# A change to a kernel

A Trainium2 kernel in raw Bass. Each change is traced through the code before it is run; then its result is given, and at the end why.

## The inputs

From the reference program:

~~~python
D_MODEL = 4096
BATCH = 1
SEQ = 256
DEPTH = 1
HEAD_DIM = 128
Q_BLOCK = 128
SUPER_LEN = 1024
ROPE_THETA = 10000.0
NORM_EPS = 1e-6
SB_HEADS = 4
DSA_HEADS = 4
DSA_KV_HEADS = 1
DSA_IDX_HEADS = 4
DSA_IDX_DIM = 64
DSA_TOPK = 256
NSA_HEADS = 4
NSA_KV_HEADS = 1
NSA_CMP_LEN = 32
NSA_CMP_STRIDE = 16
NSA_SLC_LEN = 32
NSA_N_SEL = 8
NSA_WINDOW = 512
NSA_FORCED_SCORE = 1e4
DIL_PATTERNS = ((128, 1), (512, 4), (2048, 16))
DIL_GROUPS = len(DIL_PATTERNS)
DIL_HEADS_PER_GROUP = 2
DIL_MAX_WINDOW = max(w for w, _ in DIL_PATTERNS)
N_BRANCHES = 4
GATE_RANK = 256
PEER_HEADS = 8
PEER_N_KEYS = 64
PEER_EXPERTS = PEER_N_KEYS ** 2
PEER_KEY_DIM = 128
PEER_TOPK = 16
SB_W = SB_HEADS * HEAD_DIM
DSA_Q_W = DSA_HEADS * HEAD_DIM
DSA_KV_W = DSA_KV_HEADS * HEAD_DIM
DSA_IQ_W = DSA_IDX_HEADS * DSA_IDX_DIM
NSA_Q_W = NSA_HEADS * HEAD_DIM
NSA_KV_W = NSA_KV_HEADS * HEAD_DIM
DIL_Q_W = DIL_GROUPS * DIL_HEADS_PER_GROUP * HEAD_DIM
DIL_KV_W = DIL_HEADS_PER_GROUP * HEAD_DIM
def setup_inputs(seed: int = 0) -> dict:
    key = jax.random.key(seed)
    ks = jax.random.split(key, 16)
    def nrm(k, shape, scale):
        return jax.random.normal(k, shape, jnp.float32) * scale
    return {
        'x': nrm(ks[0], (BATCH, SEQ, D_MODEL), 1.0),
        'norm_mix': 1.0 + nrm(ks[1], (DEPTH, D_MODEL), 0.02),
        'w_in': nrm(ks[2], (DEPTH, D_MODEL, IN_WIDTH), D_MODEL ** -0.5),
        'qk_gain': 1.0 + nrm(ks[3], (DEPTH, N_QK_GAINS, HEAD_DIM), 0.02),
        'nsa_pe': nrm(ks[4], (DEPTH, 2, NSA_CMP_LEN, HEAD_DIM), 0.1),
        'nsa_w1': nrm(ks[5], (DEPTH, 2, NSA_CMP_LEN, HEAD_DIM, HEAD_DIM), (NSA_CMP_LEN * HEAD_DIM) ** -0.5),
        'nsa_w2': nrm(ks[6], (DEPTH, 2, HEAD_DIM, HEAD_DIM), HEAD_DIM ** -0.5),
        'gate_down': nrm(ks[7], (DEPTH, D_MODEL, GATE_RANK), D_MODEL ** -0.5),
        'gate_up': nrm(ks[8], (DEPTH, N_BRANCHES, GATE_RANK, D_MODEL), GATE_RANK ** -0.5),
        'w_branch': nrm(ks[9], (DEPTH, BRANCH_WIDTH, D_MODEL), SB_W ** -0.5),
        'w_out': nrm(ks[10], (DEPTH, D_MODEL, D_MODEL), D_MODEL ** -0.5),
        'norm_ffn': 1.0 + nrm(ks[11], (DEPTH, D_MODEL), 0.02),
        'peer_wq': nrm(ks[12], (DEPTH, D_MODEL, PEER_HEADS * PEER_KEY_DIM), D_MODEL ** -0.5),
        'peer_subkeys': nrm(ks[13], (DEPTH, PEER_HEADS, 2, PEER_N_KEYS, PEER_KEY_DIM // 2), (PEER_KEY_DIM // 2) ** -0.5),
        'peer_u': nrm(ks[14], (DEPTH, PEER_EXPERTS, D_MODEL), D_MODEL ** -0.5),
        'peer_v': nrm(ks[15], (DEPTH, PEER_EXPERTS, D_MODEL), (PEER_HEADS * PEER_TOPK) ** -0.5),
    }
def setup_inputs(seed=0):
    import zlib
    import numpy as np
    out = dict(_drawn_inputs(seed))
    spreads = {}
    factors = {'norm_mix': 3.2, 'qk_gain': 8.0, 'nsa_pe': 3.708, 'norm_ffn': 23.199}
    for name, (base, spread) in spreads.items():
        noise = np.random.default_rng([zlib.crc32(name.encode()), seed]).standard_normal(out[name].shape)
        drawn = base * np.exp(spread * noise) if base else spread * noise
        out[name] = __import__('jax').numpy.asarray(drawn.astype(out[name].dtype))
    for name, factor in factors.items():
        out[name] = (out[name] * factor).astype(out[name].dtype)
    return out
~~~

## The kernel

This version passes the check below. Parts that the changes do not touch are left out, as marked.

~~~python
from dataclasses import dataclass
import numpy as np
import concourse.bass as bass
from concourse import mybir
F32 = mybir.dt.float32
F32R = mybir.dt.float32r
BF16 = mybir.dt.bfloat16
U32 = mybir.dt.uint32
ALU = mybir.AluOpType
ACT = mybir.ActivationFunctionType
AX = mybir.AxisListType.X
P = 128
S = 256
NT = S // P
D = 4096
# ... lines 16 to 43 left out
RING = 4
LEAD = RING - 1
CPG = KT // 2
GRP = D // 512
MERGE = ("b", "c", "d", "a")
MIX_K = {"b": 4, "c": 4, "d": 2, "a": 4}
CH_MIX = NG1 * CPG
MIX_CH, _c = {}, CH_MIX
# ... lines 52 to 54 left out
CH_OUT = _c
CH_WQ = CH_OUT + GRP * CPG
CH_U = CH_WQ + 2 * CPG
CH_V = CH_U + GRP * CPG
CH_END = CH_V + GRP * CPG
GN_MIX = NG1
GN_OUT = GN_MIX + 2 * 4 * GRP
GN_WQ = GN_OUT + GRP
GN_U = GN_WQ + 2
GN_V = GN_U + GRP
# ... lines 65 to 71 stand in the diff
    at: int
# ... lines 73 to 89 stand in the diff
    return CH_OUT + (2 * pair.order + i) * CPG + kp
NCMP = (S - 32) // 16 + 1
PH, PK = 8, 16
KB = 1024
NX2 = 24
HOT = 8
ROUNDS = S // HOT
B_READY, C_READY, D_READY, A_READY = 51, 83, 131, 179
NORM_AT = {"b": 52, "c": 91, "d": 132}
NORM_STEP = {"b": 1, "c": 2, "d": 2}
TURNS = [(52, 0, "i", (0,)), (53, 1, "i", (1,)), (54, 2, "i", (2,)),
# ... lines 101 to 104 left out
Z_TURN = 152
# ... lines 106 to 126 left out
UNITS = 4
# ... lines 128 to 152 left out
def build(nc, io):
# ... lines 154 to 189 left out
    def over(name, shape, col):
        first = PJ0 + col * 4 // 512 * 512
# ... lines 192 to 275 left out
    h_rows = at("h_rows", [P, NT, D], F32, PJ0)
    s_raw = at("s_raw", [P, 4, NF, P], F32, PJ0 + 32 * KB)
    s_hi = at("s_hi", [P, 4, NF, P], F32R, MG0)
# ... lines 279 to 311 left out
    bank_free = sems("bank_free0", "bank_free1")
# ... lines 313 to 345 left out
    s_made, s_hi_done, s_lo_done = sems("s_made", "s_hi_done", "s_lo_done")
    t_made, t_hi_done, t_lo_done, t_used = sems("t_made", "t_hi_done", "t_lo_done", "t_used")
    half_done, pure_free, block_free, last_stored = sems("half_done", "pure_free", "block_free", "last_stored")
    left_done, = sems("left_done")
    gates_hi = nc.alloc_semaphore("gates_hi")
    h_stored, h_loaded, gates_put = sems("h_stored", "h_loaded", "gates_put")
    hot_c_ready, hot_q_ready, scattered = sems("hot_c_ready", "hot_q_ready", "scattered")
    wmat_ready, wmat_hi, wmat_lo = sems("wmat_ready", "wmat_hi", "wmat_lo")
# ... lines 354 to 358 left out
            instruction.then_inc(own, 1)
            eng.wait_ge(own, count[0])
        return then
# ... lines 362 to 372 stand in the diff
        return [(out_s_hi[g][:, i, q, :], out_s_lo[g][:, i, q, :]) for i in range(4)]
    def tile_rows(h):
        return slice(h * P, (h + 1) * P)
# ... lines 376 to 387 left out
    def evacuated(eng, group):
        eng.wait_ge(bank_free[group % 2], group // 2 + 1)
        if group:
            eng.wait_ge(bank_free[(group - 1) % 2], (group - 1) // 2 + 1)
# ... lines 392 to 402 left out
    MIX_STORE = {mix_end("a", n) + LEAD + 5 + i: (n, (2 * i, 2 * i + 1)) for n in range(GRP) for i in range(2)}
    MIX_LOAD = {mix_end("a", n) + LEAD + 8: n for n in range(GRP)}
# ... lines 405 to 418 left out
    with nc.Block() as block:
        @block.sync
        def _(sp):
            def load(src, slot, width, used_by=None):
                if used_by is not None:
                    sp.wait_ge(lo_ready, used_by)
                sp.dma_start(w_raw[:, slot, 0:width], src).then_inc(raw_loaded[slot], 16)
            def load_xt(c):
                sp.dma_start(xt_raw[:, 2 * c:2 * c + 2, :], io["xt"][:, 2 * c:2 * c + 2, :]).then_inc(xt_loaded[c], 16)
# ... lines 428 to 433 left out
            def load_in(chunk, g, slot, used_by=None):
                if used_by is not None:
                    sp.wait_ge(lo_ready, used_by)
# ... lines 437 to 448 left out
            for c in range(CPG, 3 * CPG):
                load_in(c, c // CPG, c % RING, c - RING + 1)
                if 0 <= c - CPG - CONST_AT < len(constants):
                    name, t, loaded = constants[c - CPG - CONST_AT]
                    sp.dma_start(t[:], io[name]).then_inc(loaded, 16)
            for g in range(3, NG1):
# ... lines 455 to 457 left out
                if g == 6:
                    sp.wait_ge(cmp_hidden, 4)
                    sp.dma_start(dil[:], io["dil"]).then_inc(dil_loaded, 16)
            def stream(first, last):
                with sp.Fori((first - CH_MIX) // RING, (last - CH_MIX) // RING) as g:
                    for c in range(RING):
                        load(io["stream"][bass.ds(g * RING + c, 1)].rearrange("a p n -> (a p) n"), c, 1024,
                             g * RING + (CH_MIX + c - RING + 1))
            def mix_store(n, parts):
                sp.wait_ge(mix_blocked, n + 1)
                if n >= 2:
                    sp.wait_ge(mix_moved[n % 2], 16 * (n // 2))
                for a in parts:
                    sp.dma_start(mix_d[n % 2][:, :, a].rearrange("b i x -> i b x"), mix_blk[n % 2][32 * a:32 * a + 32])\
                        .then_inc(mix_stored[n % 2], 16)
            def mix_load(n):
                sp.wait_ge(mix_stored[n % 2], 64 * (n // 2 + 1))
                if n >= 2:
                    sp.wait_ge(xt_lo_done, KT + 2 * (n - 1))
                sp.dma_start(mix_t[n % 2][:].rearrange("p a q k h j -> p (a q k h j)"),
                             mix_d[n % 2].rearrange("b i a x -> (b i) (a x)")).then_inc(mix_moved[n % 2], 16)
            first, last = min(MIX_STORE) // RING * RING, -(-(max(MIX_LOAD) + 1) // RING) * RING
            stream(CH_MIX, first)
            last = max(last, OUT_PLAIN)
            for s in range(first, last):
                load(io["stream"][source(s) - CH_MIX], s % RING, 1024, s - RING + 1)
                if s in MIX_STORE:
# ... lines 485 to 491 stand in the diff
                    load(io["stream"][bass.ds(m * (2 * CPG) + place, 1)].rearrange("a p n -> (a p) n"), c % RING, 1024,
# ... lines 493 to 499 stand in the diff
        @block.tensor
        def _(pe):
            def products(parity, chunk, slot, lhs, k0, width, first, last):
                wh = [w_hi[:, slot, j * width:(j + 1) * width] for j in range(2)]
                wl = [w_lo[:, slot, j * width:(j + 1) * width] for j in range(2)]
                o = [acc[:, parity, h, 0:width] for h in range(NT)]
                pe.wait_ge(hi_ready, chunk + 1)
                for j in range(2):
                    for h in range(NT):
                        pe.matmul(o[h], lhs(k0 + j, h)[0], wh[j], start=first and j == 0, stop=False)
                for j in range(2):
                    for h in range(NT):
                        pe.matmul(o[h], lhs(k0 + j, h)[1], wh[j], start=False, stop=False)
                pe.wait_ge(lo_ready, chunk + 1)
                for j in range(2):
                    for h in range(NT):
                        mm = pe.matmul(o[h], lhs(k0 + j, h)[0], wl[j], start=False, stop=last and j == 1)
                mm.then_inc(chunk_used, 1)
# ... lines 518 to 539 left out
            def branch_products(chunk, slot, lhs, k0, first, last, before):
# ... lines 541 to 543 left out
                for h in range(NT):
                    if first and h == 0 and before:
                        pe.wait_ge(term_half, before)
# ... lines 547 to 560 left out
            def xt(k, h):
# ... lines 562 to 568 left out
            def bank(parity, uses):
                if not (isinstance(uses, int) and uses == 0):
                    pe.wait_ge(bank_free[parity], uses)
            def turn(n):
# ... lines 573 to 580 left out
                else:
                    pe.wait_ge(heads_ready, "bcd".index(br) * NT + NT)
                before = [m for m in range(n) if TURNS[m][1] == b]
                if before:
                    pe.wait_ge(turned_copied, before[-1] + 1)
# ... lines 586 to 600 left out
            def turn_z():
                last = max(n for n, t in enumerate(TURNS) if t[0] < Z_TURN)
                pe.wait_ge(turned_copied, last + 1)
# ... lines 604 to 768 left out
            def between(s):
                for n, t in enumerate(TURNS):
                    if t[0] == s:
                        turn(n)
                if s == Z_TURN:
                    turn_z()
                if s in INDEX_AT:
                    index_scores(INDEX_AT.index(s))
                if s in CMP_HID:
                    cmp_hidden_part(CMP_HID.index(s))
                if s == CMP_OUT:
                    cmp_second()
                if s == CMP_OUT + 6:
                    cmp_turn()
                for i, at_slot in enumerate(PASS_AT):
                    if s == at_slot:
                        scores(i)
                    if s == at_slot + 5:
                        turn_probs(i)
                    if s == at_slot + 7:
                        weigh_values(i)
                if s in STICK_Z:
                    stick_z_scores(STICK_Z.index(s))
                if s in STICK_SUM:
                    stick_cumulate(STICK_SUM.index(s))
                if s in STICK_V:
                    stick_values(STICK_V.index(s))
                for n in range(4):
                    if s == CH_WQ + CPG * (n // 2 + 1) + TURN_Q + n % 2:
                        turn_queries(n)
                for n in range(2):
                    if s == CH_WQ + CPG * (n + 1) + SCORE_K:
                        score_keys(n)
                if s == PICKS_TURN:
                    turn_picks()
                if s in ROUND_AT:
                    scatter(ROUND_AT[s])
# ... lines 806 to 815 left out
            for s in range(CH_MIX, CH_OUT):
                b, n, j = mix_place(s)
                before = MERGE.index(b) * GRP + n
# ... lines 819 to 836 left out
            def wait_block(pair, i, h):
                if pair.order > 2:
                    pe.wait_ge(block_free, 4 * (pair.order - 3) + 2 * i + h + 1)
                elif h == 0:
                    bank(pair_bank(pair, i), group_number(pair, i) // 2)
            def fast_products(pair, kp):
                n, a = fast_count(pair, kp), place(pair, kp, 0)
                first, last, opens = kp == pair.fast[0], kp == pair.fast[-1], kp == 0
# ... lines 845 to 848 left out
                def from_t():
                    for d in range(2):
                        pe.wait_ge(t_hi_done, 2 * n + d + 1)
                        pe.wait_ge(t_lo_done, 2 * n + d + 1)
                        if d == 0:
                            thrice(side[:, 1, :], s_tile[0], t, 0, first, last)
                            thrice(side[:, 3, :], s_tile[2], t, 1, first, last)
                        else:
                            thrice(side[:, 2, :], s_tile[1], t, 2, first, last)
                of_ring = ((side[:, 0, :], xt(2 * kp, 0), wa, 0, first), (c11, xt(2 * kp + 1, 0), wa, 1, opens),
# ... lines 859 to 866 left out
                def by_lo(i):
                    o, x, w, j, start = of_ring[i]
                    pe.wait_ge(lo_ready, a + 1 + i // 2)
                    mm = pe.matmul(o, x[0], w[1][j], start=False, stop=last and i == 0)
                    if i:
# ... lines 872 to 878 stand in the diff
                if first:
                    pe.wait_ge(s_lo_done, 12 if pair.order >= 2 else 8)
                by_hi(0)
# ... lines 882 to 891 left out
                thrice(c21, xt(2 * kp + 1, 1), t, 3, opens, False).then_inc(t_used, 1)
            def last_products(slot, kp):
                for side_n in range(2):
                    cols = slice(side_n * 256, side_n * 256 + 256)
                    o = side[:, side_n, 0:256]
                    for j in range(2):
                        wh, wl = (w[:, slot, j * 512:(j + 1) * 512][:, cols] for w in (w_hi, w_lo))
                        xh, xl = xt(2 * kp + j, 1)
# ... lines 900 to 905 left out
            def plain_products(pair, kp, i):
                s = place(pair, kp, i)
                slot, last, opened = s % RING, kp == CPG - 1, pair.fast[0] == 0
# ... lines 909 to 914 stand in the diff
                    products(pair_bank(pair, i), s, slot, xt, 2 * kp, 512, kp == 0, False)
                    return
                pe.wait_ge(hi_ready, s + 1)
                for h in range(NT):
                    if kp == 1 and h == 1:
                        wait_block(pair, 1, 1)
                    if s == CH_END - 1 and h == 1:
                        pe.wait_ge(pure_free, pair.order + 1)
# ... lines 923 to 925 left out
                    for p in range(2):
                        for j in range(2):
                            pe.matmul(o, xt(2 * kp + j, h)[p], w[0][j],
# ... lines 929 to 931 left out
                    for j in range(2):
                        stop = last or (s == CH_END - 3 and h == 1)
                        mm = pe.matmul(o, xt(2 * kp + j, h)[0], w[1][j], start=False, stop=stop and j == 1)
                    if last and h == 0:
                        mm.then_inc(half_done, 1)
                mm.then_inc(chunk_used, 1)
            def pair_products(pair):
                for s in range(pair.at, pair.at + 2 * CPG):
                    kp, i = placed(pair, s)
                    if kp not in pair.fast:
# ... lines 942 to 944 left out
            for pair in OUT_PAIRS:
                pair_products(pair)
            for s in range(OUT_PLAIN, CH_V):
                g, c = (s - CH_OUT) // CPG, (s - CH_OUT) % CPG
                gn = GN_OUT + g
                if c == 0:
                    bank(gn % 2, gn // 2)
                if g == GRP:
# ... lines 953 to 971 stand in the diff
        def _(act):
            then = chain(act, act_chain)
            act.dma_start(g_mix[:], io["g_mix"]).then_inc(g_mix_loaded, 16)
            nc.scalar.preload_act_table(ACT.Sigmoid)
            def hi(chunk, slot, width, m4):
                act.wait_ge(raw_loaded[slot], raw_parts(m4) * 16)
                if not (isinstance(chunk, int) and chunk < RING):
                    act.wait_ge(chunk_used, chunk - (RING - 1))
                nc.scalar.activation(w_hi[:, slot, 0:width], w_raw[:, slot, 0:width], ACT.Copy).then_inc(hi_ready, 1)
            def squares(i, ms):
                h, half = i // 2, slice((i % 2) * 2048, (i % 2) * 2048 + 2048)
                if ms is ms_x:
# ... lines 984 to 992 left out
            def evacuate_in(g):
# ... lines 994 to 1002 left out
                e.then_inc(bank_free[g % 2], 1)
            def copy_turned(n):
# ... lines 1005 to 1008 left out
                nc.scalar.activation(flat(feat[br][:, blocks[0]:blocks[-1] + 1, :]), side[:, b, 0:len(blocks) * S],
                                     ACT.Copy).then_inc(turned_copied, 1)
# ... lines 1011 to 1028 left out
            def cmp_first(k):
# ... lines 1030 to 1033 left out
                nc.scalar.activation(flat(cmp_pc[k % 8][:, 0]), flat(cmp_raw[part]), ACT.Copy).then_inc(cmp_p1, 1)
# ... lines 1035 to 1090 left out
            def gates(s, b, n):
                before = MERGE.index(b) * GRP + n
                act.wait_ge(chunk_used, s - LEAD + 1)
                if before >= 2:
                    act.wait_ge(gate_used, before - 1)
                for h in range(NT):
                    e = nc.scalar.activation(gate[:, n % 2, h, :], acc[:, 1, h, :], ACT.Sigmoid)
                e.then_inc(bank_free[1], 1)
            def mix_hi(n):
                act.wait_ge(mix_moved[n % 2], 16 * (n // 2 + 1))
                for j in range(2):
                    k = 4 * n + 2 * j
                    nc.scalar.activation(
                        xt_hi[:, k:k + 2, :].rearrange("p k (h a j) -> p k h a j", h=NT, a=4),
                        mix_t[n % 2][:, :, j].rearrange("p a k h j -> p k h a j"), ACT.Copy).then_inc(xt_hi_done, 1)
# ... lines 1106 to 1149 left out
            def queries(n):
# ... lines 1151 to 1156 left out
                e.then_inc(bank_free[gn % 2], 1)
# ... lines 1158 to 1161 left out
            def copy_keys(n):
                act.wait_ge(key_scores, n + 1)
                for h in range(NT):
                    nc.scalar.activation(key_s[:, h, 4 * n:4 * n + 4].rearrange("p r i c -> p i r c"),
                                         side[:, 2 * n:2 * n + 2, h * S:(h + 1) * S]
                                         .rearrange("p i (r c) -> p i r c", c=64), ACT.Copy).then_inc(act_copied, 1)
# ... lines 1168 to 1171 left out
            def put_act(g):
                act.wait_ge(chunk_used, CH_U + (g + 1) * CPG)
# ... lines 1174 to 1179 left out
                e.then_inc(bank_free[(GN_U + g) % 2], 1)
# ... lines 1181 to 1186 left out
            def wmat_hi_part(q):
                act.wait_ge(wmat_ready, q + 1)
                nc.scalar.activation(flat(xt_hi[:, 2 * q:2 * q + 2, :]), flat(wmat[:, 2 * q:2 * q + 2, :]), ACT.Copy)\
                    .then_inc(wmat_hi, 1)
            def between(s):
                for half in range(2):
                    if s - half in ROWS_AT:
# ... lines 1194 to 1196 left out
                        act.dma_start(rows[:, i // 2, part], io["x"][:, i // 2, part]).then_inc(rows_loaded[i], 16)
# ... lines 1198 to 1226 left out
                if s in STICK_ABS:
                    stick_scale(STICK_ABS.index(s))
                if s in STICK_EXPS:
                    stick_exps(STICK_EXPS.index(s))
                if s in STICK_EXP:
                    stick_soft_exp(STICK_EXP.index(s))
                if s in STICK_LN:
                    stick_soft_ln(STICK_LN.index(s))
                if s in STICK_HI:
                    stick_out_hi(STICK_HI.index(s))
# ... lines 1237 to 1240 left out
                for n in range(2):
                    if s == CH_WQ + CPG * (n + 1) + LEAD:
                        queries(n)
                    if s == CH_WQ + CPG * (n + 1) + COPY_K:
                        copy_keys(n)
# ... lines 1246 to 1252 stand in the diff
                        if s - end in MOVE_OUT:
                            i = MOVE_OUT.index(s - end)
                            take(n, (2 * i, 2 * i + 1))
                        if s - end == MOVE_IN:
                            bring(n)
                for g in range(2):
                    if s == CH_OUT + OUT_S_AT[g] + 3:
# ... lines 1260 to 1264 left out
                if s == SOFTMAX_AT + 1:
                    picks_exps()
                if s - LEAD - 1 in ROUND_AT:
# ... lines 1268 to 1273 stand in the diff
                if n:
                    act.wait_ge(t_used, n)
                for d in range(2):
                    act.wait_ge(t_made, 2 * n + d + 1)
                    nc.scalar.activation(flat(hi_tile[:, d]), flat(raw[:, d]), ACT.Copy).then_inc(t_hi_done, 1)
            def hi_half(chunk, slot):
# ... lines 1280 to 1298 stand in the diff
                    t_hi_part(pair, kp)
# ... lines 1300 to 1314 stand in the diff
                    if kp in pair.fast:
                        hi_half(s + 1, (s + 1) % RING)
                        t_hi_part(pair, kp)
                    else:
                        hi(s + 1, (s + 1) % RING, 1024, (s + 1) // RING)
        @block.vector
        def _(dve):
# ... lines 1322 to 1329 left out
            def norm_piece(br, i):
                c0, roped_n, normed, spans = HEADS[br]
                h = i % 2 if i < 4 else (i - 4) // 2
                n = "bcd".index(br) * NT + h
# ... lines 1334 to 1497 left out
            def stick_mask(u):
                dve.wait_ge(stick_soft, u + 1)
                dve.wait_ge(stick_loaded, 48)
                sp = heads2(stick_l[u])
                then(nc.vector.scalar_tensor_tensor(out=sp, in0=heads2(stick_z[u]), scalar=0.0, in1=sp,
                                                    op0=ALU.max, op1=ALU.add))
                nc.vector.tensor_tensor(sp, sp, strict2, ALU.mult).then_inc(stick_masked, 1)
# ... lines 1505 to 1520 left out
            def merge(s, b, n):
                before = MERGE.index(b) * GRP + n
                if before == 0:
                    dve.wait_ge(pv_done, len(PASSES))
                dve.wait_ge(bank_free[1], GN_MIX // 2 + before + 1)
                for h in range(NT):
                    if h == 0:
                        dve.wait_ge(branch_half, before + 1)
                    else:
                        dve.wait_ge(chunk_used, s - LEAD + 1)
                    dst = rows[:, h, n * 512:(n + 1) * 512] if b == MERGE[0] else gate[:, n % 2, h, :]
                    nc.vector.tensor_tensor(dst, acc[:, 0, h, :], gate[:, n % 2, h, :], ALU.mult)\
                        .then_inc(term_half if h == 0 else bank_free[0], 1)
                dve.wait_ge(bank_free[0], (GN_MIX + 1) // 2 + before + 1)
# ... lines 1535 to 1553 left out
            def mix_lo(n):
                for j in range(2):
                    k = 4 * n + 2 * j
                    dve.wait_ge(xt_hi_done, KT + 2 * n + j + 1)
                    out, hi = (x[:, k:k + 2, :].rearrange("p k (h a j) -> p k h a j", h=NT, a=4) for x in (xt_lo, xt_hi))
                    nc.vector.tensor_tensor(out, mix_t[n % 2][:, :, j].rearrange("p a k h j -> p k h a j"),
                                            hi.bitcast(F32), ALU.subtract).then_inc(xt_lo_done, 1)
            def h_lo(q):
                dve.wait_ge(xt_hi_done, KT + q + 1)
                k = 2 * (q - KT // 2)
                for j in range(2):
                    for h in range(NT):
                        hi, lo_ = (by_block(x)[:, h] for x in h_tile(k + j))
# ... lines 1567 to 1576 left out
            def block_act(n):
                gn = GN_U + n
                dve.wait_ge(bank_free[gn % 2], gn // 2 + 1)
# ... lines 1580 to 1583 left out
            def add_rows(g, ch0, parity, rows=rows):
                dve.wait_ge(chunk_used, g * CPG + (ch0 + CPG))
                for h in range(NT):
                    dst = rows[:, h, bass.ds(g * 512, 512)]
                    e = nc.vector.tensor_tensor(dst, acc[:, parity, h, :], dst, ALU.add)
                e.then_inc(bank_free[parity], 1)
# ... lines 1590 to 1634 left out
            def place_pairs(h, r0):
                place = pair_i[:, h, r0:r0 + UNITS, :]
# ... lines 1637 to 1738 left out
            def weigh_act(q):
# ... lines 1740 to 1743 left out
                nc.vector.tensor_tensor(w, w, act_t[:, q].rearrange("p a k h j -> p k h a j"), ALU.mult)\
                    .then_inc(wmat_ready, 1)
            def wmat_lo_part(q):
                dve.wait_ge(wmat_hi, q + 1)
                if q == 4:
                    dve.wait_ge(chunk_used, CH_V)
                if q == 12:
                    dve.wait_ge(act_stored, 64 * GRP)
                nc.vector.tensor_tensor(flat(xt_lo[:, 2 * q:2 * q + 2, :]), flat(wmat[:, 2 * q:2 * q + 2, :]),
                                        flat(xt_hi[:, 2 * q:2 * q + 2, :]).bitcast(F32), ALU.subtract)\
                    .then_inc(wmat_lo, 1)
            def between(s):
# ... lines 1756 to 1807 left out
                n, at_slot = divmod(s - CH_U - CPG, CPG)
                if 0 <= n < GRP and at_slot == BLOCK:
                    block_act(n)
                if s in OUT_OUT:
                    dve.wait_ge(x_loaded[OUT_OUT[s]], 16)
                    add_rows(OUT_OUT[s], CH_OUT, (GN_OUT + OUT_OUT[s]) % 2)
# ... lines 1814 to 1819 left out
                if s == PICKS_TURN + LEAD + 1:
# ... lines 1821 to 1823 left out
                if s - LEAD - 1 in ROUND_AT:
                    add_gates(ROUND_AT[s - LEAD - 1])
                if s in WEIGH_AT:
# ... lines 1827 to 1841 stand in the diff
                    if 0 <= s - CH_OUT - OUT_S_AT[g] - 4 < 2:
                        out_s_lo_part(g, s - CH_OUT - OUT_S_AT[g] - 4)
            def s_sum(i):
                x = wmat[:, 0:4 * NF].rearrange("p (q e j) (h t) -> p q e j h t", e=2, j=2, h=NT)[:, :, 0]
                a11, a21, a12, a22 = (x[:, :, j, h] for j in range(2) for h in range(NT))
# ... lines 1847 to 1854 stand in the diff
                else:
                    then(e)
            def s_lo_part(i):
                dve.wait_ge(s_hi_done, 4 + i + 1)
                out, raw, hi = (x[:, 2 * i:2 * i + 2].rearrange("p i q t -> p (i q t)") for x in (s_lo, s_raw, s_hi))
                nc.vector.tensor_tensor(out, raw, hi.bitcast(F32), ALU.subtract).then_inc(s_lo_done, 2)
            def out_s_sum(g, step):
# ... lines 1862 to 1864 left out
                if step == 0:
                    dve.wait_ge(xt_lo_done, KT + 2 * (k0 // 4 + nq))
                    hi, low = (t[:, k0:k0 + 4 * nq].rearrange("p (q e j) s -> p q e (j s)", e=2, j=2)[:, :, 0]
                               for t in (xt_hi, xt_lo))
                    then(nc.vector.tensor_tensor(x.rearrange("p q j h t -> p q (j h t)"),
                                                 hi.bitcast(F32), low.bitcast(F32), ALU.add))
# ... lines 1871 to 1873 left out
                else:
                    nc.vector.tensor_tensor(raw[:, 2], a11, a21, ALU.subtract)
                    nc.vector.tensor_tensor(raw[:, 3], a12, raw[:, 1], ALU.subtract).then_inc(s_made, 1)
            def out_s_lo_part(g, i):
                dve.wait_ge(s_hi_done, 2 * g + i + 1)
                nc.vector.tensor_tensor(out_s_lo[g][:, 2 * i:2 * i + 2], out_s_raw[:, 2 * i:2 * i + 2, 0:4 - 2 * g, :],
                                        out_s_hi[g][:, 2 * i:2 * i + 2].bitcast(F32), ALU.subtract).then_inc(s_lo_done, 2)
            def t_sums(pair, kp):
                n, s = fast_count(pair, kp), place(pair, kp, 0)
                a, raw = s % RING, t_tiles[pair in OUT_PAIRS][0]
                if n == 0:
                    dve.wait_ge(s_lo_done, 8)
                else:
# ... lines 1887 to 1893 stand in the diff
                nc.vector.tensor_tensor(
                    raw[:, 0], w_raw[:, a + 1, :].rearrange("p (j n) -> p j n", j=2), w_raw[:, a:a + 2, 0:512],
                    ALU.subtract).then_inc(t_made, 1)
                dve.wait_ge(t_made, 2 * n + 1)
                then(nc.vector.tensor_tensor(raw[:, 1, 0], w_raw[:, a + 1, 512:1024], raw[:, 0, 0], ALU.subtract))
                nc.vector.tensor_tensor(raw[:, 1, 1], w_raw[:, a, 512:1024], raw[:, 1, 0], ALU.subtract)\
                    .then_inc(t_made, 1)
            def t_lo_part(pair, kp):
                n = fast_count(pair, kp)
                raw, hi_tile, lo_tile = t_tiles[pair in OUT_PAIRS]
# ... lines 1904 to 1909 left out
                nc.vector.tensor_tensor(w_lo[:, slot, 512:1024], w_raw[:, slot, 512:1024],
                                        w_hi[:, slot, 512:1024].bitcast(F32), ALU.subtract).then_inc(lo_ready, 1)
            def block_rows_of(pair, i, h):
# ... lines 1913 to 1925 stand in the diff
                    c = block_rows_of(pair, 0, 0)
                    nc.vector.tensor_tensor(c, p1, c, ALU.add)
                    then(nc.vector.tensor_copy(u, p1))
                elif step == 1:
                    then(nc.vector.tensor_tensor(u, p6, u, ALU.add))
                    then(nc.vector.tensor_tensor(v, p5, u, ALU.add))
                elif step == 2:
                    c = block_rows_of(pair, 1, 0)
                    nc.vector.tensor_tensor(c, c, v, ALU.add)
                    then(nc.vector.tensor_tensor(u, p7, u, ALU.add))
                else:
                    c = block_rows_of(pair, 0, 1)
                    nc.vector.tensor_tensor(c, c, u, ALU.add)
                    then(nc.vector.tensor_tensor(v, p5, u, ALU.add))
                    c = block_rows_of(pair, 1, 1)
                    nc.vector.tensor_tensor(c, c, v, ALU.add).then_inc(pure_free, 1)
            def add_block(pair, i, h):
                if h == 0:
                    dve.wait_ge(half_done, 2 * pair.order + i + 1)
                else:
                    dve.wait_ge(chunk_used, place(pair, CPG - 1, i) + 1)
                c = block_rows_of(pair, i, h)
                e = nc.vector.tensor_tensor(c, acc[:, pair_bank(pair, i), h, :], c, ALU.add)
                if pair in V_PAIRS:
                    e.then_inc(block_free, 1)
                elif h == 1:
                    e.then_inc(bank_free[pair_bank(pair, i)], 1)
            def end_of_pair(pair, i):
                dve.wait_ge(pure_free, pair.order + 1)
                for h in range(NT):
                    add_block(pair, i, h)
            def pair_tasks(pair, kp, i, after):
                if i == 1 and kp not in pair.fast:
                    if kp + 1 in pair.fast:
# ... lines 1960 to 1967 stand in the diff
            dve.wait_ge(g_mix_loaded, 16)
            for s in range(CH_V + 2 * CPG):
                if s < CPG:
                    for k in (2 * s, 2 * s + 1):
                        dve.wait_ge(xt_hi_done, k + 1)
# ... lines 1973 to 1979 stand in the diff
                        end_of_pair(ended, 0)
                if pair and kp in pair.fast and i == 1:
                    lo_half(s, s % RING)
                    t_lo_part(pair, kp)
                else:
                    lo(s, s % RING, 2 * chunk_width(s))
                for ended in OUT_PAIRS:
# ... lines 1987 to 2000 stand in the diff
                        lo_half(s + 1, (s + 1) % RING)
# ... lines 2002 to 2011 stand in the diff
            last = V_PAIRS[-1]
            dve.wait_ge(pure_free, last.order + 1)
            dve.wait_ge(chunk_used, CH_END - 2)
            c = block_rows_of(last, 1, 1)
            then(nc.vector.tensor_tensor(c, acc[:, pair_bank(last, 1), 1, :], c, ALU.add))
            end_of_pair(last, 0)
            add_block(last, 1, 0)
            for side_n in range(2):
# ... lines 2020 to 2024 left out
                c = block_rows_of(last, 1, 1)[:, cols]
                nc.vector.tensor_tensor(c, side[:, side_n, 0:256], c, ALU.add).then_inc(block_free, 1)
        @block.gpsimd
        def _(pool):
# ... lines 2029 to 2038 left out
            def branch_rstd(br):
                for h in range(NT):
                    pool.wait_ge(head_ms_done, "bcd".index(br) * NT + h + 1)
# ... lines 2042 to 2050 left out
            pool.wait_ge(chunk_used, CH_MIX)
            for s in range(NT):
                pool.dma_start(strict[:, s * S:S + s * P], io["strict"][:, s, s * P:S]).then_inc(stick_loaded, 16)
            pool.dma_start(tri[:], io["tri"]).then_inc(stick_loaded, 16)
            pool.wait_ge(gate_used, len(MERGE) * GRP)
            pool.dma_start(iotas[:], io["iotas"]).then_inc(iotas_loaded, 16)
            for i in range(2):
                pool.wait_ge(mix_moved[i], 16 * (GRP // 2))
            for n in range(GRP):
                pool.wait_ge(chunk_used, CH_OUT + 2 + 12 * n)
                if n == 4:
                    pool.wait_ge(pure_free, 2)
                pool.dma_start(rows[:, :, n * 512:(n + 1) * 512], io["x"][:, :, n * 512:(n + 1) * 512])\
                    .then_inc(x_loaded[n], 16)
            pool.wait_ge(chunk_used, CH_WQ)
            pool.dma_start(subkeys[:], io["subkeys"]).then_inc(subkeys_loaded, 16)
            row_rstd(rstd_h, ms_h, 8)
            evacuated(pool, GN_WQ - 1)
            for h in range(NT):
                pool.wait_ge(chunk_used, CH_WQ + CPG * (h + 1))
                pool.dma_start(io["h"][:, h, :], rows[:, h, :]).then_inc(h_stored, 16)
            pool.wait_ge(chunk_used, CH_V)
            pool.wait_ge(h_stored, 32)
            for q in range(4):
                pool.wait_ge(chunk_used, CH_V + 3 * q)
                pool.dma_start(h_rows[:, :, q * 1024:(q + 1) * 1024], io["h"][:, :, q * 1024:(q + 1) * 1024])\
# ... lines 2077 to 2086 stand in the diff
def tiles(w, width):
    k, n = w.shape
    return (w.reshape(k // 256, 2, P, n // width, width).transpose(3, 0, 2, 1, 4)
            .reshape(n // width, k // 256, P, 2 * width))
def kernel(x, norm_mix, w_in, qk_gain, nsa_pe, nsa_w1, nsa_w2, gate_down, gate_up, w_branch, w_out,
# ... lines 2092 to 2113 left out
    order = lambda w: w.reshape(64, 32, 2, D).transpose(1, 2, 0, 3).reshape(D, D)
    parts.append(tiles(order(arr["peer_u"][0]).T, 512).reshape(-1, P, 1024))
    parts.append(tiles(order(arr["peer_v"][0]), 512).reshape(-1, P, 1024))
    stream = np.concatenate(parts, axis=0)
# ... lines 2118 to 2152 left out
    io, maps = {}, {}
    for n, a in host.items():
        io[n] = nc.dram_tensor("in_" + n, a.shape, F32, kind="ExternalInput").ap()
        maps["in_" + n] = a
    out = nc.dram_tensor("out_h", (1, S, D), F32, kind="ExternalOutput").ap()
    io["h"] = nc.dram_tensor("h_rows_d", (P, NT, D), F32, kind="Internal").ap()
# ... lines 2159 to 2163 left out
~~~

## The check

Each version is built for the chip and then run in the instruction-level simulator with its race detector on. The run must end, and the outputs must be finite and agree with the reference within bounds. A version can fail by a data race, a semaphore race, a deadlock, NaN or inf, wrong values, a read of memory that it has not written, or a refusal by the build. The simulator fills memory that was never written with NaN and refuses most reads of bytes that still belong to an earlier tile. The race detector takes semaphore waits and drains, with what follows from them, as order. Queue order serves between TensorE's matmuls and transposes, except in the row-tile case below; on another engine it does not order a compute instruction's write after an earlier compute instruction's read, whatever the distance. It also counts as data races, when nothing orders them, two engines on one PSUM bank and 32-partition quadrant, reads included; two matmuls from different row tiles of one tiling mode into one bank and quadrant; and two Pool instructions in which different Q7 cores both read or both write the same 16 partitions, the cores being counted from each operand's start partition. A wait on an engine's compute instruction covers its earlier compute instructions. Most reads of SBUF or PSUM bytes last written under another tensor's name are refused, padding included.

## Change 1, to the kernel above

~~~diff
--- before.py
+++ after.py
@@ -65,7 +65,8 @@
 CH_F = CH_V + 2 * CPG
 PAIRS = GRP // 2
 FAST = (0, 2, 4, 6, 8, 10)
-NF = len(FAST)
+FAST_LAST = FAST + (12,)
+NF = len(FAST_LAST)
 @dataclass(frozen=True)
 class Pair:
     order: int
@@ -73,17 +74,35 @@
     fast: tuple
     first_t: int
 OUT_PAIRS = (Pair(0, CH_OUT, FAST[4:], 0), Pair(1, CH_OUT + 2 * CPG, FAST, 2))
-V_PAIRS = tuple(Pair(2 + m, CH_F + 2 * CPG * m, FAST, 2 + (m + 1) * NF) for m in range(PAIRS - 1))
+V_PAIRS = (Pair(2, CH_V, FAST[4:], 8), Pair(3, CH_F, FAST, 10), Pair(4, CH_F + 2 * CPG, FAST, 16),
+           Pair(5, CH_F + 4 * CPG, FAST_LAST, 22))
 OUT_PLAIN = CH_OUT + 4 * CPG
+HEAD = {0: 2, 2: 4}
+def place(pair, kp, i):
+    head = HEAD.get(pair.order, 0)
+    return pair.at + (head * i + kp if kp < head else 2 * kp + i)
+def placed(pair, s):
+    p, head = s - pair.at, HEAD.get(pair.order, 0)
+    return (p % head, p // head) if p < 2 * head else (p // 2, p % 2)
+def unrolled_pair(s):
+    if CH_V <= s < CH_F:
+        return V_PAIRS[0]
+    return OUT_PAIRS[(s - CH_OUT) // (2 * CPG)] if CH_OUT <= s < OUT_PLAIN else None
+def source(s):
+    pair = unrolled_pair(s)
+    if pair is None:
+        return s
+    kp, i = placed(pair, s)
+    return (CH_OUT + 2 * pair.order * CPG if pair in OUT_PAIRS else CH_V) + i * CPG + kp
 def place(pair, kp, i):
     return pair.at + (2 * i + kp if pair.order == 0 and kp < 2 else 2 * kp + i)
 def placed(pair, s):
     p = s - pair.at
     return (p % 2, p // 2) if pair.order == 0 and p < 4 else (p // 2, p % 2)
-def out_pair(s):
+def unrolled_pair(s):
     return OUT_PAIRS[(s - CH_OUT) // (2 * CPG)] if CH_OUT <= s < OUT_PLAIN else None
 def source(s):
-    pair = out_pair(s)
+    pair = unrolled_pair(s)
     if pair is None:
         return s
     kp, i = placed(pair, s)
@@ -362,11 +381,11 @@
     def put_part(n, g):
         return side[:, n % 2, :].rearrange("p (t g q) -> p g q t", g=2, q=32)[:, g]
     def group_number(pair, i):
-        return GN_OUT + 2 * pair.order + i if pair in OUT_PAIRS else GN_V + 2 * (pair.order - 1) + i
+        return GN_OUT + 2 * pair.order + i if pair in OUT_PAIRS else GN_V + 2 * (pair.order - 2) + i
     def pair_bank(pair, i):
         return group_number(pair, i) % 2
     def s_tiles(pair, kp):
-        q = FAST.index(kp)
+        q = FAST_LAST.index(kp)
         if pair in V_PAIRS:
             return [(s_hi[:, i, q, :], s_lo[:, i, q, :]) for i in range(4)]
         g, q = q // 4, q % 4
@@ -485,7 +504,9 @@
                     mix_store(*MIX_STORE[s])
                 if s in MIX_LOAD:
                     mix_load(MIX_LOAD[s])
-            stream(last, CH_F)
+            stream(last, CH_V)
+            for s in range(CH_V, CH_F):
+                load(io["stream"][source(s) - CH_MIX], s % RING, 1024, s - RING + 1)
             with sp.Fori(1, PAIRS) as m:
                 for c in range(2 * CPG):
                     place = CH_V - CH_MIX + (c % 2) * CPG + c // 2
@@ -493,7 +514,7 @@
                          m * (2 * CPG) + (CH_V + c - RING + 1))
             first = (GRP - 2) * 512
             for i, (h, c0, c1) in enumerate(((0, 0, 512), (1, 0, 512), (0, 512, 1024), (1, 512, 768), (1, 768, 1024))):
-                sp.wait_ge(block_free, 4 * (PAIRS - 2) + i + 1)
+                sp.wait_ge(block_free, 4 * (PAIRS - 1) + i + 1)
                 sp.dma_start(io["out"][:, h, first + c0:first + c1],
                              h_rows[:, h, first + c0:first + c1]).then_inc(last_stored, 16)
             sp.wait_ge(last_stored, 16 * 5)
@@ -872,7 +893,9 @@
                         mm.then_inc(chunk_used, 1)
                 if pair.order == 0:
                     pe.wait_ge(xt_lo_done, KT + kp + 1)
-                if first and pair.order in (1, 3, 4):
+                if pair.order == 2:
+                    pe.wait_ge(wmat_lo, kp + 1)
+                if first and pair.order in (1, 3, 4, 5):
                     pe.wait_ge(pure_free, pair.order)
                 if first and pair.order == 2:
                     pe.wait_ge(gates_put, ROUNDS)
@@ -909,6 +932,8 @@
                 w = ring(slot)
                 if pair.order == 0:
                     pe.wait_ge(xt_lo_done, KT + kp + 1)
+                if pair.order == 2:
+                    pe.wait_ge(wmat_lo, kp + 1)
                 if kp == 0:
                     wait_block(pair, i, 0)
                 if not last and not (opened and i == 1 and kp == 1) and s != CH_END - 3:
@@ -953,19 +978,6 @@
                     pe.wait_ge(xt_lo_done, KT + KT // 2 + c + 1)
                 products(gn % 2, s, s % RING, xt if s < CH_WQ else x2, 2 * c, 512, c == 0, c == CPG - 1)
                 between(s)
-            for s in range(CH_V, CH_V + CPG):
-                c = s - CH_V
-                if c == 0:
-                    bank(GN_V % 2, GN_V // 2)
-                pe.wait_ge(wmat_lo, c + 1)
-                products(GN_V % 2, s, s % RING, xt, 2 * c, 512, c == 0, c == CPG - 1)
-                between(s)
-            def group_one():
-                bank((GN_V + 1) % 2, (GN_V + 1) // 2)
-                for s in range(CH_V + CPG, CH_F):
-                    c = s - CH_V - CPG
-                    products((GN_V + 1) % 2, s, s % RING, xt, 2 * c, 512, c == 0, c == CPG - 1)
-            group_one()
             for pair in V_PAIRS:
                 pair_products(pair)
         @block.scalar
@@ -1246,7 +1258,7 @@
                 for n in range(4):
                     if s == CH_WQ + CPG * (n // 2 + 1) + COPY_Q + n % 2:
                         copy_queries(n)
-                if s >= CH_U + CPG and (s - CH_U) % CPG == LEAD:
+                if CH_U + CPG <= s < CH_V + CPG and (s - CH_U) % CPG == LEAD:
                     put_act((s - CH_U) // CPG - 1)
                 for ends, take, bring in ((ROW_END, rows_out, rows_in), (ACT_END, act_out, act_in)):
                     for n, end in ends.items():
@@ -1268,6 +1280,8 @@
                     put_gates(ROUND_AT[s - LEAD - 1])
                 if s - 1 in WEIGH_AT:
                     wmat_hi_part(WEIGH_AT[s - 1])
+                if s == CH_V + 13:
+                    s_hi_part()
             def t_hi_part(pair, kp):
                 n = fast_count(pair, kp)
                 raw, hi_tile, _ = t_tiles[pair in OUT_PAIRS]
@@ -1280,19 +1294,26 @@
                 act.wait_ge(raw_loaded[slot], raw_parts(chunk // RING) * 16)
                 act.wait_ge(chunk_used, chunk - (RING - 1))
                 nc.scalar.activation(w_hi[:, slot, 512:1024], w_raw[:, slot, 512:1024], ACT.Copy).then_inc(hi_ready, 1)
+            def s_hi_part():
+                act.wait_ge(s_made, 3)
+                act.wait_ge(wmat_lo, NF)
+                for i in range(2):
+                    nc.scalar.activation(s_hi[:, 2 * i:2 * i + 2].rearrange("p i q t -> p (i q t)"),
+                                         s_raw[:, 2 * i:2 * i + 2].rearrange("p i q t -> p (i q t)"),
+                                         ACT.Copy).then_inc(s_hi_done, 1)
             def out_s_hi_part(g):
                 act.wait_ge(s_made, g + 1)
                 for i in range(2):
                     nc.scalar.activation(out_s_hi[g][:, 2 * i:2 * i + 2],
                                          out_s_raw[:, 2 * i:2 * i + 2, 0:4 - 2 * g, :], ACT.Copy).then_inc(s_hi_done, 1)
             act.wait_ge(g_mix_loaded, 16)
-            for s in range(CH_V + CPG):
+            for s in range(CH_F):
                 if s < CPG:
                     act.wait_ge(xt_loaded[s], 16)
                     for k in (2 * s, 2 * s + 1):
                         nc.scalar.activation(xt_hi[:, k, :], xt_raw[:, k, :], ACT.Copy, scale=g_mix[:, k:k + 1])\
                             .then_inc(xt_hi_done, 1)
-                pair = out_pair(s)
+                pair = unrolled_pair(s)
                 kp, i = placed(pair, s) if pair else (None, None)
                 if pair and kp in pair.fast and i == 1:
                     hi_half(s, s % RING)
@@ -1300,15 +1321,7 @@
                 else:
                     hi(s, s % RING, 2 * chunk_width(s), s // RING)
                 between(s)
-            for s in range(CH_V + CPG, CH_F):
-                hi(s, s % RING, 1024, s // RING)
-                if s == CH_F - 6:
-                    act.wait_ge(s_made, 3)
-                    for i in range(2):
-                        nc.scalar.activation(s_hi[:, 2 * i:2 * i + 2].rearrange("p i q t -> p (i q t)"),
-                                             s_raw[:, 2 * i:2 * i + 2].rearrange("p i q t -> p (i q t)"),
-                                             ACT.Copy).then_inc(s_hi_done, 1)
-            for pair in V_PAIRS:
+            for pair in V_PAIRS[1:]:
                 for kp in range(CPG):
                     s = place(pair, kp, 0)
                     hi(s, s % RING, 1024, s // RING)
@@ -1827,15 +1840,11 @@
                     weigh_act(WEIGH_AT[s])
                 if s in WMAT_LO_AT:
                     wmat_lo_part(WMAT_LO_AT[s])
-                if s == CH_V + CPG + LEAD:
-                    dve.wait_ge(h_loaded, 64)
-                    add_rows(0, CH_V, GN_V % 2, h_rows)
-                if CH_F - 12 <= s < CH_F - 8:
-                    s_sum(s - (CH_F - 12))
-                if CH_F - 5 <= s < CH_F - 3:
-                    s_lo_part(s - (CH_F - 5))
-                if s == CH_F - 1:
-                    t_sums(V_PAIRS[0], 0)
+                if CH_V + 9 <= s < CH_V + 13:
+                    s_sum(s - (CH_V + 9))
+                if s == CH_V + 14:
+                    s_lo_part(0)
+                    s_lo_part(1)
                 for g in range(2):
                     if 0 <= s - CH_OUT - OUT_S_AT[g] < 3:
                         out_s_sum(g, s - CH_OUT - OUT_S_AT[g])
@@ -1847,8 +1856,7 @@
                 in0, in1, op = ((a21, a22, ALU.add), (s_raw[:, 0], a11, ALU.subtract),
                                 (a11, a21, ALU.subtract), (a12, s_raw[:, 1], ALU.subtract))[i]
                 if i == 0:
-                    dve.wait_ge(wmat_lo, CPG)
-                    dve.wait_ge(wmat_hi, CPG)
+                    dve.wait_ge(wmat_ready, 2 * NF - 1)
                 e = nc.vector.tensor_tensor(s_raw[:, i], in0, in1, op)
                 if i == 3:
                     e.then_inc(s_made, 1)
@@ -1887,7 +1895,7 @@
                     dve.wait_ge(t_lo_done, 2 * n)
                 if kp == pair.fast[0] and pair.order == 2:
                     dve.wait_ge(s_lo_done, 12)
-                if kp == pair.fast[0] and pair.order in (1, 3, 4):
+                if kp == pair.fast[0] and pair.order in (1, 3, 4, 5):
                     dve.wait_ge(pure_free, pair.order)
                 for i in range(2):
                     dve.wait_ge(raw_loaded[a + i], raw_parts(s // RING) * 16)
@@ -1913,13 +1921,15 @@
                 if pair in OUT_PAIRS:
                     n = 2 * pair.order + i
                     return rows[:, h, n * 512:(n + 1) * 512]
-                n = 2 * (pair.order - 1) + i
+                n = 2 * (pair.order - 2) + i
                 return h_rows[:, h, n * 512:(n + 1) * 512]
             def add_pure(pair, step):
                 u, v = (t[:] for t in (out_sums if pair in OUT_PAIRS else sums))
                 p1, p5, p6, p7 = (side[:, i, :] for i in range(4))
                 if step == 0:
                     dve.wait_ge(t_used, pair.first_t + len(pair.fast))
+                    if pair.order == 2:
+                        dve.wait_ge(h_loaded, 64)
                     if pair in OUT_PAIRS:
                         for i in range(2):
                             dve.wait_ge(x_loaded[2 * pair.order + i], 16)
@@ -1960,8 +1970,11 @@
                         t_sums(pair, kp + 1)
                     elif kp == CPG - 1 and after is not None:
                         t_sums(after, 0)
-                if kp in (13, 14):
+                if kp in (13, 14) and pair.fast[-1] < 12:
                     add_pure(pair, 2 * (kp - 13) + i)
+                if kp == 15 and pair.fast[-1] == 12:
+                    add_pure(pair, 2 * i)
+                    add_pure(pair, 2 * i + 1)
             nc.vector.memset(warm[:], 0.0).then_inc(warm_ready, 1)
             nc.vector.memset(cmp_zero[:], 0.0).then_inc(zero_ready, 1)
             nc.vector.memset(half_exp, -0.5).then_inc(half_ready, 1)
@@ -1973,7 +1986,7 @@
                         nc.vector.scalar_tensor_tensor(
                             out=xt_lo[:, k, :], in0=xt_raw[:, k, :], scalar=g_mix[:, k:k + 1],
                             in1=xt_hi[:, k, :].bitcast(F32), op0=ALU.mult, op1=ALU.subtract).then_inc(xt_lo_done, 1)
-                pair = out_pair(s)
+                pair = unrolled_pair(s)
                 kp, i = placed(pair, s) if pair else (None, None)
                 for ended in OUT_PAIRS:
                     if s == ended.at + 2 * CPG + 2:
@@ -1987,14 +2000,14 @@
                     if s == ended.at + 2 * CPG + 2:
                         end_of_pair(ended, 1)
                 if pair:
-                    pair_tasks(pair, kp, i, OUT_PAIRS[1] if pair.order == 0 else None)
+                    pair_tasks(pair, kp, i, {0: OUT_PAIRS[1], 2: V_PAIRS[1]}.get(pair.order))
                 between(s)
-            for pair in V_PAIRS:
-                before = V_PAIRS[pair.order - 3] if pair.order > 2 else None
-                after = V_PAIRS[pair.order - 1] if pair.order < 4 else None
+            for pair in V_PAIRS[1:]:
+                before = V_PAIRS[pair.order - 3]
+                after = V_PAIRS[pair.order - 1] if pair.order < 5 else None
                 for kp in range(CPG):
                     s = place(pair, kp, 0)
-                    if kp == 1 and before:
+                    if kp == 1:
                         end_of_pair(before, 0)
                     lo(s, s % RING, 1024)
                     if kp in pair.fast:
@@ -2002,10 +2015,7 @@
                         t_lo_part(pair, kp)
                         continue
                     if kp == 1:
-                        if before:
-                            end_of_pair(before, 1)
-                        else:
-                            add_rows(1, CH_V, (GN_V + 1) % 2, h_rows)
+                        end_of_pair(before, 1)
                     pair_tasks(pair, kp, 0, after)
                     lo(s + 1, (s + 1) % RING, 1024)
                     pair_tasks(pair, kp, 1, after)
@@ -2077,10 +2087,7 @@
                     .then_inc(h_loaded, 16)
             pool.wait_ge(h_loaded, 64)
             for n in range(GRP - 2):
-                if n < 2:
-                    pool.wait_ge(bank_free[(GN_V + n) % 2], (GN_V + n) // 2 + 1)
-                else:
-                    pool.wait_ge(block_free, 2 * (n - 1))
+                pool.wait_ge(block_free, 2 * (n + 1))
                 pool.dma_start(io["out"][:, :, n * 512:(n + 1) * 512],
                                h_rows[:, :, n * 512:(n + 1) * 512]).then_inc(stored, 16)
             pool.wait_ge(stored, 16 * (GRP - 2))
~~~

### Trace

1. Hunks in order.
- Constants: FAST_LAST is added and NF goes from 6 to 7.
- Pairs and mapping: V_PAIRS becomes four pairs, order 2 starting at CH_V. HEAD is added, with new `place`, `placed`, `unrolled_pair`, `source`. Below them the context keeps `def place` and `def placed`, and `def out_pair(s)` is renamed `def unrolled_pair(s)`.
- Numbering: group_number, s_tiles.
- SP: stream ends at CH_V, then an unrolled load of CH_V..CH_F using `source(s)`; the last block_free counts change.
- PE: wmat_lo waits in fast and plain products; pure_free for order 5; the two plain V group loops are removed.
- ACT: put_act bound, s_hi_part at CH_V+13, main loop to CH_F, the old CH_V+CPG..CH_F loop removed, V loop over V_PAIRS[1:].
- DVE: add_rows(0/1) removed, s_sum at CH_V+9.., s_lo at CH_V+14, the explicit `t_sums(V_PAIRS[0], 0)` removed, s_sum's wait changed, block rows, h_loaded wait, add_pure placing, main loop through `unrolled_pair`, V loop over V_PAIRS[1:].
- Pool: output stores all wait block_free.

2. Which definitions are live? Python binds the last `def` of a name in a module. After the added four functions the file still has:
- `def place(pair, kp, i): return pair.at + (2 * i + kp if pair.order == 0 and kp < 2 else 2 * kp + i)`
- `def placed(pair, s): p = s - pair.at; return (p % 2, p // 2) if pair.order == 0 and p < 4 else (p // 2, p % 2)`
- `def unrolled_pair(s): return OUT_PAIRS[(s - CH_OUT) // (2 * CPG)] if CH_OUT <= s < OUT_PLAIN else None`
- `def source(s)`, ending in `return CH_OUT + (2 * pair.order + i) * CPG + kp`.

These come later, so they win. HEAD is then used by no live function, and `unrolled_pair(s)` is None for every s in CH_V..CH_F. All calls inside `build` look the global names up at run time and see the late versions.

3. SP with the live functions. For s in CH_V..CH_F (32 chunks, since KT = 32 and CPG = 16), `source(s)` returns s. Chunk CH_V+p is thus group p // 16, row pair p % 16. No semaphore differs from a correct load, so SP does not block by itself; only the data order is at stake.

4. PE over the same range. `for pair in V_PAIRS: pair_products(pair)` starts with order 2 at CH_V. `placed` gives (p // 2, p % 2): chunk CH_V+1 is taken as kp 0, i 1, while SP loaded group 0, row pair 1. That alone would give wrong sums, provided the run goes that far. The plain part before kp 8 is kp 0..7, chunks CH_V..CH_V+15. Its waits are `pe.wait_ge(wmat_lo, kp + 1)`, hi_ready, lo_ready and the bank. The removed loop needed wmat_lo c+1 at chunk CH_V+c; now kp+1 is needed only at CH_V+2kp, so the demand comes later than before.

5. PE at kp 8. `FAST[4:]` is (8, 10), so fast_products is entered for kp 8, chunks CH_V+16 and CH_V+17. It contains `pe.wait_ge(t_hi_done, 2 * n + d + 1)` and the same for t_lo_done. The body of fast_count is not printed, but `dve.wait_ge(t_used, pair.first_t + len(pair.fast))` fixes the numbering: order 0 is n = 0..1, order 1 is n = 2..7, order 2 has first_t 8. So n = 8, and PE needs t_hi_done ≥ 17.

6. Who raises t_hi_done? `t_hi_part` increments it twice per call. In the main ACT loop it is called only under `if pair and kp in pair.fast and i == 1`. OUT pairs give 2 + 6 = 8 calls, hence 16. For s in CH_V..CH_F, pair is None, so ACT runs the else branch, `hi(s, ...)`, with no t part. The other caller is the loop `for pair in V_PAIRS[1:]`, which starts at order 3 and follows the whole main loop.

7. Could ACT reach that second loop while PE is held? `hi` has `act.wait_ge(chunk_used, chunk - (RING - 1))`. The last trip, chunk CH_V+31, needs chunk_used ≥ CH_V+28. PE held in kp 8 has used at most chunks CH_V..CH_V+17, so chunk_used is at most CH_V+18 wherever in fast_products the wait sits. Chunk CH_V+22 needs CH_V+19. ACT stops there or sooner, and t_hi_done stays at 16.

8. The DVE side, as a cross-check. `if pair: pair_tasks(...)` is skipped in this range, so `t_sums` for order 2 is never issued. The diff also removes `if s == CH_F - 1: t_sums(V_PAIRS[0], 0)`. t_lo_part needs the same `pair` condition. t_made therefore stays at 16, and even an ACT wait for t_made 17 would have no source before pair 3. DVE's own chunk work follows hi and the ring, which are stopped. PE waits for DVE and ACT, and they wait for chunk_used from PE: a closed cycle.

9. Could s_hi_part or s_sum stop the run earlier? s_sum at CH_V+9 waits `wmat_ready, 2 * NF - 1` = 13, and s_hi_part waits wmat_lo 7 at CH_V+13. WEIGH_AT and WMAT_LO_AT are left out, so this stays open. A shortfall there would be another hang, not a different kind of failure. s_lo_part at CH_V+14 waits s_hi_done 5 and 6, raised by ACT at CH_V+13, before ACT needs DVE for chunk 14.

10. Space and names. s_raw grows from 4·6·128·4 = 12288 to 14336 bytes per partition, at PJ0+32 KiB; s_hi grows likewise at MG0. The map's neighbours are left out. `wmat[:, 0:4 * NF]` is 28 of 32 columns, and q = 7 divides. Whether the earlier s_sum and s_hi writes overlap bytes still in use by weigh_act rests on unseen addresses; the added wmat_lo ≥ 7 wait covers part of it. FAST_LAST.index serves every kp in FAST, and printed uses of out_pair are all renamed.

11. The PSUM banks of order 2. `bank(pair_bank(pair, i), group_number // 2)` with group_number GN_V + i follows the numbering of the removed loops. put_act for the last U group still runs, at CH_V+LEAD, within the new bound. No new conflict before kp 8 is shown. `if first and pair.order == 2: pe.wait_ge(gates_put, ROUNDS)` stands for the side bank.

12. Weighing. The shadowed functions leave order 2 as a pair for PE but as plain chunks for SP, ACT and DVE. The wrong chunk order would spoil values, but the run cannot end: PE waits for t_hi_done 17 with 16 ever reachable, on every schedule. A race on unseen addresses is only possible. The forecast is a deadlock in the first V pair.

Verdict before the run: it deadlocks (chance of passing: 2 in 100).

### Result

The version deadlocked.

~~~text
DeadlockException: Deadlock detected!
simulate(): machine quiescent with 18 timeline(s) still parked — deadlock:
  core 0 I-11226: parked on SemWait { wait: SyncWait { sync_type: semaphore, id: 228, ant_name: Some("t_hi_done"), wait_mode: sem_ge_imm, wait_value: Some(17), wait_reg: None }, receive_overhead_ns: 12 }
  core 0 I-1378: parked on SemWait { wait: SyncWait { sync_type: semaphore, id: 105, ant_name: Some("lo_ready"), wait_mode: sem_ge_imm, wait_value: Some(575), wait_reg: None }, receive_overhead_ns: 0 }
  core 0 I-15602: parked on SemWait { wait: SyncWait { sync_type: semaphore, id: 106, ant_name: Some("chunk_used"), wait_mode: sem_ge_imm, wait_value: Some(571), wait_reg: None }, receive_overhead_ns: 8 }
  core 0 I-19285: parked on SemWait { wait: SyncWait { sync_type: semaphore, id: 104, ant_name: Some("hi_ready"), wait_mode: sem_ge_imm, wait_value: Some(575), wait_reg: None }, receive_overhead_ns: 7 }
[cut]
~~~

## Trying a fix

Steps 2, 6 and 7 found it: t_hi_done stays below 17 because the later `def unrolled_pair` hides V_PAIRS[0], and hi stops on chunk_used 571. Deleting all four later definitions leaves SP, PE, ACT and DVE one mapping, which also cures the wrong `source` and unused HEAD.

~~~diff
--- before.py
+++ after.py
@@ -95,17 +95,4 @@
     kp, i = placed(pair, s)
     return (CH_OUT + 2 * pair.order * CPG if pair in OUT_PAIRS else CH_V) + i * CPG + kp
-def place(pair, kp, i):
-    return pair.at + (2 * i + kp if pair.order == 0 and kp < 2 else 2 * kp + i)
-def placed(pair, s):
-    p = s - pair.at
-    return (p % 2, p // 2) if pair.order == 0 and p < 4 else (p // 2, p % 2)
-def unrolled_pair(s):
-    return OUT_PAIRS[(s - CH_OUT) // (2 * CPG)] if CH_OUT <= s < OUT_PLAIN else None
-def source(s):
-    pair = unrolled_pair(s)
-    if pair is None:
-        return s
-    kp, i = placed(pair, s)
-    return CH_OUT + (2 * pair.order + i) * CPG + kp
 NCMP = (S - 32) // 16 + 1
 PH, PK = 8, 16
~~~

With order 2 visible, DVE issues t_sums at CH_V+15 and ACT raises t_hi_done to 17 and 18 at CH_V+17. The head of four gives bank GN_V+1 time for put_act. The s_lo_done wait of 12 likely passed already. Open risks are the T tiles, now written 16 chunks earlier, and the larger s_raw and s_hi, whose neighbours are left out; a hidden overlap could race. The printed counts agree, so passing is more likely than not. Chance of passing: 72 in 100.

The patched version passed the check.

The run confirms the deletion, though the patched version was not run on a chip. The patch cures the fault: it adds no wait and gives up no part of the change. The forecast's overlap worry rested on left-out addresses; the check found no conflict there. No other printed place needs the same mend. Removing `unrolled_pair` or `source` alone was not tested.

## Why change 1 failed

In Python the last `def` of a module-level name holds, and functions called inside `build` look it up at run time. Before the change `place`, `placed`, `out_pair` and `source` had a single definition each, and the first two V groups ran as plain chunks on every engine, for which the None that `out_pair` returned was right. The rule comes from the code and Python's name binding. A chip would hang too: the Trainium skill's page on debugging hangs names unsatisfiable semaphore waits as a cause.

The trace in hindsight. The forecast was right. Steps 2, 5, 6 and 7 decided it: shadowed functions, a demand of 17 against 16 increments, and ACT held by the ring. If ACT stopped at CH_V+22, the farthest that step 7 allows, CH_V is 574 - 22 = 552; its definition is partly left out, so that is likely only.

The doubts of step 9 are settled by the patched version, which ran to its end: the waits on wmat_ready 13 and wmat_lo 7 can be met. Step 10's addresses rest on left-out lines; the patched version passed with no race reported there. Step 4's wrong chunk order never reached an output in the failing run. It is gone in the patched version, since the live `source` then reorders CH_V to CH_F.

To carry over. When a change adds or generalises module-level functions, check whether an older definition of the same name stands further down, and evaluate every engine's loop with the last one. Then count the increments that each wait in the newly covered range can receive.
